# A change to a kernel

A Trainium2 kernel in raw Bass. Each change is traced through the code before it is run; then its result is given, and at the end why.

## The inputs

From the reference program:

~~~python
D_MODEL = 2048
BATCH = 1
SEQ = 256
DEPTH = 1
HEAD_DIM = 128
N_HEADS_A = 8
N_HEADS_B = 8
D_A = N_HEADS_A * HEAD_DIM
D_B = N_HEADS_B * HEAD_DIM
D_MIX = D_A + D_B
IDX_HEADS = 16
IDX_DIM = 64
DSA_TOPK_MAX = 256
MOBA_BLOCK = 256
MOBA_TOPK_MAX = 3
DSA_Q_CHUNK = 64
MOBA_Q_CHUNK = 16
RMS_EPS = 1e-6
NEG_INF = -1e30
COL_WIDTHS = [D_A, D_A, D_A, D_A,
              IDX_HEADS * IDX_DIM, IDX_DIM, IDX_HEADS,
              D_B, D_B, D_B, D_B]
D_IN = sum(COL_WIDTHS)
COL_SPLITS = [int(s) for s in np.cumsum(COL_WIDTHS)[:-1]]
CHUNK = 64
N_META = 16
D_ATTN = D_MODEL // 2
ATTN_HEADS = D_ATTN // HEAD_DIM
POOL_WINDOWS = (2, 4, 8, 16)
N_POOL_GROUPS = len(POOL_WINDOWS)
D_POOL = D_MODEL // 2
POOL_GROUP_DIM = D_POOL // N_POOL_GROUPS
D_FF = 11 * D_MODEL // 4
CONV_WIDTH = 3
Q_BLOCK = 128
EPS = 1e-6
SPLIT_SIZES = (D_ATTN, D_ATTN, D_ATTN, ATTN_HEADS, D_POOL, D_MODEL, D_MODEL)
SPLIT_IDX = tuple(int(i) for i in np.cumsum(SPLIT_SIZES)[:-1])
def setup_inputs(seed=0):
    out = dict(first_inputs(seed))
    for name, value in second_inputs(seed + 1).items():
        if name != "x":
            out[name + "_2"] = value
    return out
def setup_inputs(seed=0):
    import zlib
    import numpy as np
    out = dict(_drawn_inputs(seed))
    spreads = {}
    factors = {'b_ada': 5.698,
     'g_norm': 4.213,
     'q_norm_a': 8.0,
     'k_norm_a': 8.0,
     'k_norm_idx': 5.832,
     'q_norm_b': 8.0,
     'k_norm_b': 8.0,
     'mix_pre_g_2': 3.045,
     'mix_post_g_2': 13.31,
     'ffn_pre_g_2': 9.49,
     'ffn_conv_b_2': 10.053,
     'ffn_post_g_2': 20.787}
    for name, (base, spread) in spreads.items():
        noise = np.random.default_rng([zlib.crc32(name.encode()), seed]).standard_normal(out[name].shape)
        drawn = base * np.exp(spread * noise) if base else spread * noise
        out[name] = __import__('jax').numpy.asarray(drawn.astype(out[name].dtype))
    for name, factor in factors.items():
        out[name] = (out[name] * factor).astype(out[name].dtype)
    return out
~~~

## The kernel

This version passes the check below. Parts that the changes do not touch are left out, as marked.

~~~python
import numpy as np
from contextlib import ExitStack
import concourse.bass as bass
from concourse import mybir
FP32 = mybir.dt.float32
F32R = mybir.dt.float32r
ALU = mybir.AluOpType
ACT = mybir.ActivationFunctionType
AX = mybir.AxisListType
P = 128
D = 2048
DC = D // P
SEQ = 256
META = 16
ROWS = META + SEQ
CONV = 3
LIVE0 = META - (CONV - 1)
LIVE = ROWS - LIVE0
# ... lines 19 to 100 left out
def memory(nc, ctx, A):
    M = Memory()
    M.nc, M.A = nc, A
# ... lines 104 to 113 left out
        M.end = end
        return t
    M.raw = [put(f"raw{s}", [P, PIECE]) for s in range(SLOTS)]
    M.hi = [put(f"w_hi{s}", [P, PIECE], F32R) for s in range(SLOTS)]
    M.lo = [put(f"w_lo{s}", [P, PIECE], F32R) for s in range(SLOTS)]
    M.rT = put("rT", [P, DC * ROWS])
    act_at = at["o"]
    M.act_hi = put("act_hi", [P, DC * ROWS], F32R)
    M.act_lo = put("act_lo", [P, DC * ROWS], F32R)
    M.ada_first = put("ada_first", [P, D], offset=act_at)
    M.ident = put("ident", [P, P])
    M.ones = put("ones", [P, ROWS])
    M.c1 = put("cols1", [P, V1_N])
    M.c2 = put("cols2", [P, V2_N])
    M.cc = put("conv_cols", [P, 4 * CT])
    M.gqk = put("gain_qk", [P, 8])
    M.qsc = put("scale_qkv", [P, 6])
    M.bqkv = put("bias_qkv", [P, 24])
    M.bgate = put("bias_gates", [P, 32])
    M.silu_c = put("silu_c", [P, DC])
    M.shift = put("shift", [P, DC])
    M.gs = put("gain_scaled", [P, DC])
    M.gate = put("gate", [P, DC])
    M.slopes = put("slopes", [P, HEADS])
    M.w_idx = put("w_idx_rows", [P, 2 * IDX_HEADS])
    M.nmax = put("neg_max", [P, 4])
    M.sums = put("sums", [P, 4])
    M.rinv = put("rinv", [P, 4])
    M.ss8 = put("sumsq_parts", [P, 8])
    M.rsf = put("final_stats", [P, 8])
    M.eps = put("eps_col", [P, 1])
    M.cq = put("c_q", [P, 24])
    q0 = at["o"]
    M.region = q0
    ada_at = q0
    M.ada_x = [put(f"ada_x{s}", [P, D], offset=ada_at + s * 8192) for s in range(2)]
    M.ya_hi = put("ya_hi", [P, 8 * SEQ], F32R, ada_at)
    M.ya_lo = put("ya_lo", [P, 8 * SEQ], F32R, ada_at + 8192)
    M.ada_acc = put("ada_acc", [P, D], offset=ada_at + 16384)
    s_at = ada_at + 24576
    M.store = put("store", [P, 7 * 8 * SEQ], offset=s_at)
    store = lambda n: s_at + n * 8192
    M.x_rows = put("x_rows", [P, 2 * D], offset=store(1))
    M.meta_rows = put("meta_rows", [META, D], offset=store(3))
    M.c_rows = put("c_rows", [DC, P], offset=store(4) + 4096)
    M.vec1 = put("vec1", [V1_N, P], offset=store(4))
    M.vec2 = put("vec2", [V2_N, P], offset=store(4) + 512)
    M.vecc = put("vec_conv", [CT, 4 * P], offset=store(4) + 1024)
    M.idx_score = put("idx_score", [P, 384], offset=store(5))
    M.work = put("select_work", [P, 384], offset=store(5) + 1536)
    M.max8 = put("max8", [P, 16], offset=store(5) + 3072)
    M.kst = put("k_idx_raw", [P, SEQ], offset=store(5) + 3584)
    M.knn = put("k_idx_normed", [IDX_DIM, SEQ], offset=store(5) + 4608)
    M.dup = put("dup64", [IDX_DIM, P], offset=store(5) + 5632)
    M.relu = put("relu_logits", [P, 2 * 384], offset=store(6))
    M.qi_st = put("q_idx_staged", [P, 2 * SEQ], offset=store(6) + 3072)
    x = s_at + 7 * 8192
    M.sq = put("squares", [P, 4 * SEQ], offset=x)
    M.rs = put("rstd", [P, 4 * SEQ], offset=x + 4096)
    M.q_st = put("q_staged", [P, 2 * SEQ], offset=x + 8192)
    M.v_st = put("v_staged", [P, 2 * SEQ], offset=x + 10240)
    M.v_rows = put("v_rows", [P, 2 * SEQ], offset=x + 12288)
    M.prob = put("prob", [P, 2 * 384], offset=x + 14336)
    M.probT = put("probT", [P, 2 * 384], offset=x + 17408)
    M.dist = put("dist", [P, 384], offset=x + 20480)
    M.dist_sel = put("dist_selected", [P, 384], offset=x + 22016)
    M.k_idx = put("k_idx_twice", [P, SEQ], offset=x + 23552)
    M.qkv = put("qkv", [P, 24 * ROWS], offset=q0)
    M.pool_a = put("pool_a", [P, 8 * ROWS], offset=q0 + 8 * ROWS * 4)
    M.pool_b = put("pool_b", [P, 8 * ROWS], offset=q0 + 16 * ROWS * 4)
    g_at = q0 + 24 * ROWS * 4
    M.u = put("u", [P, 8 * ROWS], offset=g_at)
    g_at += 8 * ROWS * 4
    M.G = put("gates", [P, 32 * LIVE], offset=g_at)
    x = g_at + 32 * LIVE * 4
    M.o_hi = put("o_hi", [P, 8 * LIVE], F32R, x)
    M.o_lo = put("o_lo", [P, 8 * LIVE], F32R, x + 8 * LIVE * 4)
    x += 16 * LIVE * 4 + 64
    x = (x + 31) // 32 * 32
    M.ssum = put("sumsq", [P, ROWS], offset=x)
    M.rs2 = put("rstd2", [P, ROWS], offset=x + 1088)
    M.tmp2 = put("rstd2_tmp", [P, ROWS], offset=x + 2176)
    y = x + 3264
    M.sqr = put("squares2", [P, 4 * ROWS], offset=y)
    M.ht = put("h_part", [P, 4 * ROWS], offset=y + 4352)
    z = y
    M.prob2 = put("prob2", [P, 688], offset=z)
    M.probT2 = put("probT2", [P, 3 * LIVE], offset=z + 2752)
    M.mask2 = put("mask2", [P, 688], offset=z + 5856)
    M.q_st2 = put("q_staged2", [P, LIVE + 2], offset=z + 8608)
    M.v_st2 = put("v_staged2", [P, ROWS], offset=z + 9664)
    M.v_rows2 = put("v_rows2", [P, 3 * P], offset=z + 10752)
    M.e8 = put("head_row", [HEADS, P], offset=z + 12288)
    M.fx = put("log_f", [HEADS, 2 * ROWS], offset=z + 12800)
    M.F = put("ffn_act", [P, FC * SEQ], offset=q0)
    x = q0 + FC * SEQ * 4
    M.r_rows = put("r_rows", [P, 2 * D], offset=x)
    M.g_row = put("post_gain_rows", [P, D], offset=x + 16384)
    M.d_hi = put("down_hi", [P, 4 * SEQ], F32R, x + 24576)
    M.d_lo = put("down_lo", [P, 4 * SEQ], F32R, x + 28672)
    x += 32768
    M.gt = put("conv_gate", [P, 4 * SEQ], offset=x)
    M.gg = put("gelu_gate", [P, 4 * SEQ], offset=x + 4096)
    M.vt = put("conv_val", [P, 4 * SEQ], offset=x + 8192)
    M.y = put("y_out", [P, 2 * D], offset=act_at)
    M.acc = [nc.alloc_psum_tensor(f"acc{m}", [P, 512], FP32) for m in range(4)]
    M.X = nc.alloc_psum_tensor("psum_x", [P, 1024], FP32)
    M.Y = nc.alloc_psum_tensor("psum_y", [P, 1024], FP32)
    M.val = [M.X[:, 0:512], M.X[:, 512:1024], M.Y[:, 0:512], M.Y[:, 512:1024]]
    def sem(name):
        return ctx.enter_context(nc.semaphore(name))
    M.vec_in = sem("vec_in")
    M.c_in = sem("c_in")
    M.c_t = sem("c_t")
    M.ident_ready = sem("ident_ready")
    M.x_in = sem("x_in")
    M.consts = sem("consts")
    M.v1_t = sem("v1_t")
    M.cols = sem("cols")
    M.v2_t = sem("v2_t")
    M.silu_c_done = sem("silu_c_done")
    M.xt_ready = sem("xt_ready")
    M.xt_done = sem("xt_done")
    M.xsum = sem("xsum")
    M.ada_cols = sem("ada_cols")
    M.gate_cols = sem("gate_cols")
    M.gate_done = sem("gate_done")
    M.ss_ready = sem("ss_ready")
# ... lines 242 to 364 left out
    M.mk, n = {}, 0
    for name, chunks in (("qidx0", 16), ("out_a", 8), ("out_b", 8), ("qkv2", 16), ("attn_o", 8),
                         ("pool_w", 8), ("pool_o", 8), ("out2", 16), ("up", 16)):
        M.mk[name] = n
# ... lines 369 to 375 left out
def sp_program(M, sp):
# ... lines 377 to 392 left out
    for g in range(4):
# ... lines 394 to 399 left out
        with sp.Fori(0, DC // 4 - 1) as i:
# ... lines 401 to 464 left out
def pool_program(M, pool):
# ... lines 466 to 505 left out
    for turn, (q_tile, v_tile, vjob) in enumerate(((8, 24, "v_a"), (32, 48, "v_b"))):
# ... lines 507 to 511 left out
    def sum_squares(base, count, first=0):
        with pool.Fori(0, 3) as i:
            for b in range(4):
                pool.wait_ge(M.sq_done, base + 4 * i + b + 1)
                pool.wait_ge(M.ssum_done, count + 4 * i + b)
                pool.tensor_tensor(M.ssum[:, first:ROWS], M.ssum[:, first:ROWS],
                                   M.sqr[:, b * ROWS + first:(b + 1) * ROWS], ALU.add).then_inc(M.ssum_done, 1)
    pool.wait_ge(M.act_ready, M.mk["qkv2"])
    pool.memset(M.ssum[:, :], 0.0).then_inc(M.ssum_done, 1)
    sum_squares(0, 1)
    pool.wait_ge(M.act_ready, M.mk["qkv2"] + 16)
    for t, (c0, n, rows) in enumerate(((0, 144, P), (144, ROWS, P), (416, ROWS, 2))):
# ... lines 524 to 587 left out
def pe_program(M, pe):
# ... lines 589 to 623 left out
    transpose(M.Y[:, 1008:1024], M.c_rows[:, :], DC).then_inc(M.c_t, 1)
# ... lines 625 to 629 left out
    for k in range(DC):
# ... lines 631 to 639 left out
    sum_x(M, pe, DC - 2)
    sum_x(M, pe, DC - 1)
# ... lines 642 to 654 left out
    panel(job["qidx0"], 0, acts=M.mk["qidx0"])
# ... lines 656 to 754 left out
    def gate_cols():
        pe.wait_ge(M.ada_used[1], DC // 2)
        pe.wait_ge(M.o_done, 4)
        for m in range(DC):
# ... lines 759 to 761 left out
    for n, name in enumerate(("z_a", "z_b")):
# ... lines 763 to 773 left out
    for name in ("out_a", "out_b"):
        o = job[name]
        panel(o, 0, acts=M.mk[name])
        with pe.Fori(0, o.n - 1) as i:
            panel(o, i + 1)
    def live_sums(count, squares, first=0):
        pe.wait_ge(M.ssum_done, count)
        pe.matmul(M.X[:, 0:ROWS], ones[:, 0:P], M.ssum[:, :], start=True, stop=False)
        for b in range(4):
            pe.wait_ge(M.sq_done, squares + b + 1)
            ins = pe.matmul(M.X[:, first:ROWS], ones[:, 0:P], M.sqr[:, b * ROWS + first:(b + 1) * ROWS],
# ... lines 785 to 788 left out
    panel(q, 0, acts=M.mk["qkv2"])
# ... lines 790 to 793 left out
    def c_rows():
        pe.wait_ge(M.c_ready, 1)
        for t, n in enumerate((P, P, 2)):
# ... lines 797 to 800 left out
    def unit2(h, k_off):
        tiles = ((0, 144, P), (144, ROWS, P), (512, ROWS, 2))
        def score():
# ... lines 804 to 809 left out
            for t, (c0, n, rows) in enumerate(tiles):
# ... lines 811 to 849 left out
    panel(o, 0, acts=M.mk["attn_o"])
# ... lines 851 to 853 left out
    for j in range(4):
        pe.wait_ge(M.lo_ready[j], w.raw0 + 1)
        pe.wait_ge(M.act_ready, M.mk["pool_w"] + 2 * (j + 1))
# ... lines 857 to 870 left out
    panel(o, 0, acts=M.mk["pool_o"])
# ... lines 872 to 874 left out
    panel(o, 0, acts=M.mk["out2"])
# ... lines 876 to 878 left out
    for k in range(DC):
        pe.wait_ge(M.sq_done, 33 + k)
        ins = pe.matmul(M.X[:, 512:512 + LIVE], ones[:, 0:P], M.sqr[:, (k % 4) * ROWS:(k % 4) * ROWS + LIVE],
                        start=k == 0, stop=k == DC - 1)
        ins.then_inc(M.xsum, 1)
# ... lines 884 to 894 left out
    panel(up, 0, {1: [stream_rows(0), stream_rows(1)], 3: [stream_rows(2), stream_rows(3)],
                  5: [stream_rows(4), stream_rows(5)], 6: [stream_rows(6), stream_rows(7)]}, acts=M.mk["up"])
# ... lines 897 to 903 left out
    def down_panel(i, first=False, last=False):
        steps = [(j, (0, 1)) for j in range(down.J)]
        if last:
            steps = steps[:4] + [(j, (t,)) for t in range(2) for j in range(4, 8)]
        for j, rows in steps:
            s, kk, half = j % SLOTS, j // 2, j % 2
            pe.wait_ge(M.lo_ready[s], down.raw0 + down.turn(i, j) + 1)
            pe.wait_ge(M.dl_ready, 4 * i + kk + 1)
            for t in rows:
                for e in range(2):
                    cb = 2 * half + e
                    out = banks[t][cb][:, 0:512]
                    start, stop = first and kk == 0, last and kk == 3
                    if start and t == 0:
                        pe.wait_ge(M.acc_free[cb], down.free0[cb])
                    if start and t == 1:
                        pe.wait_ge(M.val_free[cb], up.n // 2)
                    at = kk * SEQ + t * P
                    d_hi, d_lo = M.d_hi[:, at:at + P], M.d_lo[:, at:at + P]
                    w_hi, w_lo = M.hi[s][:, e * 512:(e + 1) * 512], M.lo[s][:, e * 512:(e + 1) * 512]
                    pe.matmul(out, d_lo, w_hi, start=start, stop=False)
                    pe.matmul(out, d_hi, w_lo, start=False, stop=False)
                    ins = pe.matmul(out, d_hi, w_hi, start=False, stop=stop)
            if last and j == down.J - 1:
                ins.then_inc(M.down_done, 1)
            elif rows != (0,):
                ins.then_inc(M.used[s], 1)
    down_panel(0, first=True)
    with pe.Fori(0, down.n - 2) as i:
        down_panel(i + 1)
    down_panel(down.n - 1, last=True)
def sum_x(M, pe, k):
    pe.wait_ge(M.xt_done, k + 1)
    ins = pe.matmul(M.X[:, 512:512 + SEQ], M.ones[:, 0:P], M.sq[:, (k % 4) * SEQ:(k % 4 + 1) * SEQ],
                    start=k == 0, stop=k == DC - 1)
    ins.then_inc(M.xsum, 1)
def act_program(M, act):
    A, job = M.A, M.job
    ch = Chain(act, M.chain_a)
    def table(n):
        act.add_instruction(mybir.InstLoadActFuncSet(
            name=M.nc.get_next_instruction_name(), act_func_set_id=n,
            engine=mybir.EngineType.Activation, ins=[], outs=[]))
    up_pairs = job["up"].n // 2
    def split(job, i, j, pair=None, part=0):
        s = j % SLOTS
        act.wait_ge(M.raw_in[s], 16 * (job.raw0 + job.turn(i, j) + 1))
        at_least(act, M.used[s], job.used0[s] + (job.normal(i, j) if s == 3 else job.turn(i, j)))
        if j == 3 and job.name == "up":
            if part == 0:
                at_least(act, M.val_ready[3], pair)
            else:
                act.wait_ge(M.acc_ready[3], job.ready0[3] + pair + 1)
        elif j == 3 and job.name == "down":
            act.wait_ge(M.val_ready[3], up_pairs)
        if j == 3 and job.name != "up":
            at_least(act, M.acc_ready[3], job.ready0[3] + (0 if job.name in ("pool_w", "down") else i))
        act.activation(M.hi[s][:, 0:job.width], M.raw[s][:, 0:job.width], ACT.Copy).then_inc(M.hi_ready[s], 1)
    def panel(job, i, after={}, before={}, pair=None, part=0):
        for j in range(job.J):
            for step in before.get(j, ()):
                step()
            split(job, i, j, pair, part)
            for step in after.get(j, ()):
                step()
    def rstd(sem, count, src, dst, tmp, n, rows=P):
        act.wait_ge(sem, count)
        ch.step(act.activation(dst, src, ACT.Ln, bias=M.eps[0:rows, :], scale=1.0 / n))
        ch.step(act.activation(dst, dst, ACT.Exp, scale=-0.5))
        act.activation(tmp, dst, ACT.Square).then_inc(M.y2_ready, 1)
    def split_acts(name, chunks, src, dst, shift=None, source=0, waits=None, scale=1.0):
        def go():
            for c in chunks:
                if source is not None:
                    act.wait_ge(M.src_ready, source + c + 1)
                if waits is not None:
                    waits(c)
                if shift is None:
                    ins = act.activation(dst(c), src(c), ACT.Copy, scale=scale)
                else:
                    ins = act.activation(dst(c), src(c), ACT.Identity, bias=shift(c))
                ins.then_inc(M.ahi_ready, 1)
        return go
    def pairs(J, *args, **kw):
# ... lines 988 to 995 stand in the diff
    act.dma_start(M.meta_rows[:, :], A["meta_tokens_2"]).then_inc(M.x_in, 16)
    act.wait_ge(M.c_t, 1)
    act.activation(M.silu_c[:, :], M.Y[:, 1008:1024], ACT.Silu).then_inc(M.silu_c_done, 1)
    for row, n, src in ((V1_C, 16, A["c"]), (V1_BADA, 48, A["b_ada"]), (V1_G, 16, A["g_norm"]),
                        (V1_QA, 1, A["q_norm_a"]), (V1_KA, 1, A["k_norm_a"]),
                        (V1_QB, 1, A["q_norm_b"]), (V1_KB, 1, A["k_norm_b"])):
        act.dma_start(M.vec1[row:row + n, :], src.rearrange("a (r c) -> (a r) c", c=P)).then_inc(M.vec_in, 16)
    for half in range(2):
        act.dma_start(M.vec1[V1_KI:V1_KI + 1, half * IDX_DIM:(half + 1) * IDX_DIM],
                     A["k_norm_idx"]).then_inc(M.vec_in, 16)
    tiles = lambda v: v.rearrange("a (r c) -> (a r) c", c=P)
    for row, n, src in ((V2_PRE, 16, tiles(A["mix_pre_g_2"])), (V2_POST, 16, tiles(A["mix_post_g_2"])),
                        (V2_FFN, 16, tiles(A["ffn_pre_g_2"])), (V2_QKV, 24, tiles(A["b_in_2"][:, 0:3072])),
                        (V2_F, 1, tiles(A["b_in_2"][:, 3072:3200])),
                        (V2_UG, 40, tiles(A["b_in_2"][:, 3080:8200])), (V2_PS, 8, tiles(A["pool_scale_2"]))):
        act.dma_start(M.vec2[row:row + n, :], src).then_inc(M.v_in, 16)
    for t in range(CONV):
        act.dma_start(M.vecc[:, t * P:(t + 1) * P], tiles(A["ffn_conv_w_2"][:, t])).then_inc(M.v_in, 16)
    act.dma_start(M.vecc[:, 3 * P:4 * P], tiles(A["ffn_conv_b_2"])).then_inc(M.v_in, 16)
    act.wait_ge(M.v1_t, 1)
    act.activation(M.c1[:, :], M.Y[:, 0:V1_N], ACT.Copy).then_inc(M.cols, 1)
    act.wait_ge(M.cols, 1)
    for n, (col, f) in enumerate(((V1_QA, HD ** -0.5), (V1_KA, 1.0), (V1_QB, HD ** -0.5), (V1_KB, 1.0))):
        for t in range(2):
            act.activation(M.gqk[:, 2 * n + t:2 * n + t + 1], M.c1[:, col:col + 1], ACT.Copy, scale=f)
    table(TABLE_LN_EXP)
    for k in range(DC):
        act.wait_ge(M.xt_ready, k + 1)
        if k >= 4:
            act.wait_ge(M.xsum, k - 3)
        act.activation(M.rT[:, k * ROWS:(k + 1) * ROWS], M.acc[k % 4][:, 0:ROWS], ACT.Copy)
        act.activation(M.sq[:, (k % 4) * SEQ:(k % 4 + 1) * SEQ], M.acc[k % 4][:, META:ROWS], ACT.Square
                       ).then_inc(M.xt_done, 1)
    rstd(M.xsum, DC, M.X[:, 512:512 + SEQ], M.rs[:, 0:SEQ], M.rs[:, SEQ:2 * SEQ], D)
    act.wait_ge(M.v2_t, 1)
    act.activation(M.c2[:, :], M.Y[:, 512:512 + V2_N], ACT.Copy)
    act.activation(M.cc[:, 3 * CT:4 * CT], M.Y[:, 128:128 + CT], ACT.Copy)
    act.activation(M.cc[:, 0:3 * CT], M.Y[:, 640:640 + 3 * CT], ACT.Copy).then_inc(M.cols, 1)
    act.wait_ge(M.cols, 2)
    act.activation(M.bqkv[:, 0:8], M.c2[:, V2_QKV:V2_QKV + 8], ACT.Copy, scale=HD ** -0.5)
    act.activation(M.bqkv[:, 8:24], M.c2[:, V2_QKV + 8:V2_QKV + 24], ACT.Copy)
    ch.step(act.activation(M.bgate[:, :], M.c2[:, V2_UG + 8:V2_UG + 40], ACT.Copy, scale=0.5), wait=False)
    def hi_of(k, c0=0, n=SEQ):
        return M.act_hi[:, ROWS * k + c0:ROWS * k + c0 + n]
    def stored(job, i, tile, func=ACT.Copy, squares=None):
        def go():
            for m in range(4):
                act.wait_ge(M.acc_ready[m], job.ready0[m] + i + 1)
                dst = M.store[:, ds((tile + m) * SEQ if isinstance(tile, int) else (tile * SEQ + m * SEQ), SEQ)]
                ins = act.activation(dst, M.acc[m][:, 0:SEQ], func)
                if squares is not None:
                    if m == 0:
                        act.wait_ge(M.rs_ready, squares)
                    ins = act.activation(M.sq[:, m * SEQ:(m + 1) * SEQ], M.acc[m][:, 0:SEQ], ACT.Square)
                ins.then_inc(M.acc_free[m], 1)
        return go
    q0, strip, q1 = job["qidx0"], job["strip"], job["qidx1"]
    h = pairs(8, "qidx0", lambda c: M.sq[:, (c % 4) * SEQ:(c % 4 + 1) * SEQ], hi_of,
              shift=lambda c: M.shift[:, c:c + 1], source=0)
    panel(q0, 0, {n: [h[n]] for n in range(8)})
    panel(strip, 0, {2: [stored(q0, 0, 0)]})
    def strip_stored():
        act.wait_ge(M.acc_ready[3], strip.ready0[3] + 1)
        act.activation(M.kst[:, :], M.acc[3][:, 0:SEQ], ACT.Copy)
        act.activation(M.sq[0:IDX_DIM, 0:SEQ], M.acc[3][0:IDX_DIM, 0:SEQ], ACT.Square
                       ).then_inc(M.acc_free[3], 1)
    def k_idx_rstd():
        rstd(M.ss_ready, 1, M.Y[0:IDX_DIM, 0:SEQ], M.rs[0:IDX_DIM, 0:SEQ], M.rs[0:IDX_DIM, SEQ:2 * SEQ],
             IDX_DIM, IDX_DIM)
    def k_idx_store():
        act.wait_ge(M.kd_ready, 1)
        act.activation(M.k_idx[:, :], M.X[:, 512:512 + SEQ], ACT.Copy).then_inc(M.kidx_ready, 1)
    panel(q1, 0, {2: [strip_stored], 4: [k_idx_rstd]})
    def qk_rstd(ss, before):
        def go():
            act.wait_ge(M.norm_done, before + 1)
            rstd(M.ss_ready, ss, M.Y[:, :], M.rs[:, :], M.sq[:, :], HD)
        return go
    def relus(n):
        def go():
# ... lines 1076 to 1136 left out
    def stream_squares(base, i):
        def go():
            for m in range(4):
# ... lines 1140 to 1144 left out
                act.activation(M.sqr[:, m * ROWS:(m + 1) * ROWS], src, ACT.Square).then_inc(M.sq_done, 1)
# ... lines 1146 to 1189 left out
    def exps2(h):
        def go():
            act.wait_ge(M.nm2_ready, h + 1)
            for t, (c0, n, rows) in enumerate(tiles2):
                part = M.prob2[0:rows, c0:c0 + n]
                ins = act.activation(part, part, ACT.Exp, bias=M.nmax[0:rows, t:t + 1],
                                     accum_out=M.sums[0:rows, t:t + 1])
            ins.then_inc(M.e2_ready, 1)
        return go
    def probs_a2(h):
        def go():
            act.wait_ge(M.pt2_ready, h + 1)
            at_least(act, M.o2_ready, h)
            act.activation(M.probT2[:, 0:LIVE], M.X[:, 0:LIVE], ACT.Copy)
            act.activation(M.probT2[0:16, 2 * LIVE:2 * LIVE + 130], M.X[0:16, LIVE:LIVE + 130], ACT.Copy
                           ).then_inc(M.pt2_a, 1)
        return go
    def out2_stored(h):
        def go():
            act.wait_ge(M.o2_ready, h + 1)
            act.activation(M.qkv[:, ds(h * ROWS, LIVE)], M.Y[:, 512:512 + LIVE], ACT.Copy
                           ).then_inc(M.o2_done, 1)
        return go
    table(TABLE_EXP_TANH)
    panel(g2, 0, {2: [u_stored(1)], 5: [exps2(0)], 7: [probs_a2(0)]})
    with act.Fori(0, g2.n - 2) as i:
        panel(g2, i + 1, {2: [out2_stored(i), gates_stored(i)], 5: [exps2(i + 1)], 7: [probs_a2(i + 1)]})
    ao, pw, ao3, po, o2 = job["attn_o"], job["pool_w"], job["attn_o3"], job["pool_o"], job["out2"]
    def o_done(c):
        act.wait_ge(M.o2_done, c + 1)
    oh = pairs(4, "attn_o", lambda c: M.qkv[:, c * ROWS:c * ROWS + LIVE],
               lambda c: M.o_hi[:, c * LIVE:(c + 1) * LIVE], source=None, waits=o_done)
    panel(g2, g2.n - 1, {2: [out2_stored(6), gates_stored(6)], 3: [oh[0]], 4: [oh[1]], 5: [exps2(7)],
                         6: [oh[2]], 7: [probs_a2(7)]})
    panel(ao, 0, {2: [out2_stored(7), oh[3], gates_stored(7), lambda: table(TABLE_LN_EXP)]})
    panel(ao, 1)
    def d_done(c):
        act.wait_ge(M.d_done, c // 2 + 1)
    yp = M.qkv[:, 0:8 * ROWS]
    def pooled_stored(n):
        def go():
            act.wait_ge(M.used[n], pw.used0[n] + 1)
            for e in range(2):
                m = 2 * n + e
                act.activation(yp[:, m * ROWS:m * ROWS + LIVE], M.acc[m % 4][:, 0:LIVE], ACT.Copy,
                               scale=M.c2[:, V2_PS + m:V2_PS + m + 1]).then_inc(M.acc_free[m % 4], 1)
        return go
    panel(ao, 2, {3: [split_acts("pool_w", range(8), lambda c: M.u[:, c * ROWS + LIVE0:(c + 1) * ROWS],
                                 lambda c: hi_of(c, 0, LIVE), source=None, waits=d_done)]})
    panel(pw, 0, {3: [pooled_stored(0), pooled_stored(1)]})
    def yp_done(c):
        act.wait_ge(M.acc_free[c % 4], pw.free0[c % 4] + c // 4 + 1)
    ph = pairs(4, "pool_o", lambda c: yp[:, c * ROWS:c * ROWS + LIVE],
               lambda c: hi_of(8 + c, 0, LIVE), source=None, waits=yp_done)
    panel(ao3, 0, {1: [pooled_stored(2), pooled_stored(3)], 2: ph[0:2], 3: ph[2:4]})
    panel(po, 0)
    with act.Fori(0, po.n - 2) as i:
        panel(po, i + 1)
    def m_done(c):
        act.wait_ge(M.m_sum, c + 1)
        if c >= 8:
            act.wait_ge(M.m_sum, 16)
    mx = pairs(8, "out2", lambda c: M.G[:, c * LIVE:(c + 1) * LIVE],
               lambda c: hi_of(c, 0, LIVE), source=None, waits=m_done, scale=0.5)
    panel(po, po.n - 1, {n: [mx[n]] for n in range(4)})
    panel(o2, 0, {3: mx[4:6], 4: [mx[6]], 5: [mx[7]]})
    def mixed_stored(i):
        def go():
            for m in range(4):
                act.wait_ge(M.acc_ready[m], o2.ready0[m] + i + 1)
                act.activation(M.G[:, ds((16 + 4 * i + m) * LIVE if isinstance(i, int) else
                                         i * 4 * LIVE + (16 + m) * LIVE, LIVE)], M.acc[m][:, 0:LIVE], ACT.Copy,
                               scale=M.c2[:, ds(4 * i + m + V2_POST, 1)])
                act.wait_ge(M.ssum_done, 4 * i + m + 11)
                ins = act.activation(M.sqr[:, m * ROWS + LIVE0:(m + 1) * ROWS], M.acc[m][:, 0:LIVE], ACT.Square)
                ins.then_inc(M.acc_free[m], 1)
                act.wait_ge(M.acc_free[m], o2.free0[m] + i + 1)
                act.sem_inc(M.sq_done, 1)
        return go
    with act.Fori(0, o2.n - 1) as i:
# ... lines 1270 to 1276 stand in the diff
                act.wait_ge(M.r_pool, 1)
            if c >= 4:
                act.wait_ge(M.xsum, DC + c - 3)
            act.activation(M.sqr[:, (c % 4) * ROWS:(c % 4) * ROWS + LIVE],
                           M.rT[:, c * ROWS + LIVE0:(c + 1) * ROWS], ACT.Square).then_inc(M.sq_done, 1)
    def rows_stored(n):
        def go():
            act.wait_ge(M.rr_t, n + 1)
            act.activation(M.r_rows[:, n * 512:(n + 1) * 512], M.val[n % 4], ACT.Copy
                           ).then_inc(M.rr_done, 1)
        return go
    first = spread(([mixed_stored(3)],
                            [live_rstd(M.ss_ready, 11, M.X[:, LIVE0:ROWS], LIVE0, LIVE), new_squares,
                             live_rstd(M.xsum, 2 * DC, M.X[:, 512:512 + LIVE], LIVE0, LIVE)]),
                        "up", ht(LIVE), lambda c: hi_of(c, 0, LIVE), source=48)
    first[5] = [*first[5], rows_stored(0), rows_stored(1)]
    first[7] = [*first[7], rows_stored(2), rows_stored(3)]
    panel(up, 0, first, pair=0)
    def conv_first(i, part, dst):
        def go():
            if part == 0:
                at_least(act, M.gg_ready, i)
            else:
                at_least(act, M.F_ready, i)
            for m in range(4):
                if part == 0:
                    act.wait_ge(M.acc_ready[m], up.ready0[m] + i + 1)
                else:
                    act.wait_ge(M.val_ready[m], i + 1)
                tile = i * 4 + (part * FC + m)
                act.activation(dst[:, m * SEQ:(m + 1) * SEQ], (M.acc, M.val)[part][m][:, CONV - 1:LIVE], ACT.Identity,
                               scale=M.cc[:, ds(tile + 2 * CT, 1)], bias=M.cc[:, ds(tile + 3 * CT, 1)]
                               ).then_inc(M.cv_ready, 1)
        return go
    def gelu(i):
        def go():
            act.wait_ge(M.acc_free[3], up.free0[3] + i + 1)
            at_least(act, M.F_ready, i)
            act.activation(M.gg[:, :], M.gt[:, :], ACT.Gelu_apprx_tanh).then_inc(M.gg_ready, 1)
        return go
    panel(up, 1, {1: [rows_stored(4), rows_stored(5)], 2: [rows_stored(6), rows_stored(7), conv_first(0, 0, M.gt)],
                  3: [gelu(0)]}, pair=0, part=1)
    def pair_of_panels(i):
        panel(up, 2 * i, {2: [conv_first(i - 1, 1, M.vt)]}, pair=i, part=0)
        panel(up, 2 * i + 1, {2: [conv_first(i, 0, M.gt)], 3: [gelu(i)]}, pair=i, part=1)
    pair_of_panels(1)
    with act.Fori(0, up_pairs - 2) as i:
        pair_of_panels(i + 2)
    def down_act(i, kk):
        def go():
            act.wait_ge(M.F_ready, i + 1)
            at_least(act, M.used[(2 * kk + 1) % 4],
                     0 if isinstance(i, int) and i == 0 else
                     down.used0[(2 * kk + 1) % 4] + 2 * i - 1 + kk // 2)
            act.activation(M.d_hi[:, kk * SEQ:(kk + 1) * SEQ], M.F[:, ds(i * 4 * SEQ + kk * SEQ, SEQ)], ACT.Copy
                           ).then_inc(M.dh_ready, 1)
        return go
    mk = lambda i: {2 * kk: [down_act(i, kk)] for kk in range(4)}
    panel(down, 0, {2: [conv_first(10, 1, M.vt)]}, mk(0))
    with act.Fori(0, down.n - 1) as i:
        panel(down, i + 1, {}, mk(i + 1))
    table(TABLE_LN_EXP)
    for t in range(2):
        act.wait_ge(M.down_done, t + 1)
        for c in range(4):
            n = 4 * t + c
            ins = act.activation(M.F[:, n * 512:(n + 1) * 512], (M.acc, M.val)[t][c][:, 0:512], ACT.Square,
                                 accum_out=M.ss8[:, n:n + 1])
        ins.then_inc(M.fin_ss, 1)
        act.wait_ge(M.fin_v, t + 1)
        ch.step(act.activation(M.rsf[:, 2 + t:3 + t], M.rsf[:, t:t + 1], ACT.Ln))
        ch.step(act.activation(M.rsf[:, 2 + t:3 + t], M.rsf[:, 2 + t:3 + t], ACT.Exp, scale=-0.5))
        act.activation(M.rsf[:, 4 + t:5 + t], M.rsf[:, 2 + t:3 + t], ACT.Square).then_inc(M.fin_ls, 1)
def dve_program(M, dve):
    job = M.job
    ch = Chain(dve, M.chain_v)
    store = M.store
    def stt(out, in0, scalar, in1, op0, op1):
        return dve.scalar_tensor_tensor(out, in0, scalar, in1, op0, op1)
    def split(job, i, j):
        s = j % SLOTS
        dve.wait_ge(M.hi_ready[s], job.hi0 + job.turn(i, j) + 1)
        dve.tensor_tensor(M.lo[s][:, 0:job.width], M.raw[s][:, 0:job.width],
                          M.hi[s][:, 0:job.width].bitcast(FP32), ALU.subtract).then_inc(M.lo_ready[s], 1)
    def panel(job, i, after={}, before={}):
        for j in range(job.J):
            for step in before.get(j, ()):
                step()
            split(job, i, j)
            for step in after.get(j, ()):
                step()
    def refine(count, n, src, dst, tmp):
        dve.wait_ge(M.y2_ready, count)
        ch.step(stt(tmp, src, n * EPS, tmp, ALU.add, ALU.mult))
        ch.step(dve.tensor_scalar(tmp, tmp, -0.5 / n, 1.5, ALU.mult, ALU.add))
        dve.tensor_tensor(dst, dst, tmp, ALU.mult).then_inc(M.rs_ready, 1)
        dve.wait_ge(M.rs_ready, count)
    def pairs(J, name, make, low):
        def mk(n):
            def go():
                if make is not None:
                    for c in (2 * n, 2 * n + 1):
                        if c >= 4:
                            dve.wait_ge(M.act_ready, M.mk[name] + c - 3)
                        make(c)
                for c in (2 * n, 2 * n + 1):
                    dve.wait_ge(M.ahi_ready, M.mk[name] + c + 1)
                    low(c).then_inc(M.act_ready, 1)
            return go
# ... lines 1386 to 1393 stand in the diff
    ch.step(dve.memset(M.ada_first[:, :], 0.0), wait=False)
    ch.step(dve.memset(M.ada_acc[:, :], 0.0))
    dve.wait_ge(M.consts, 1)
    dve.wait_ge(M.silu_c_done, 1)
    for g in range(4):
        part = ada_sums(M, g)
        def rows_summed(i):
            for s in range(SLOTS):
                dve.wait_ge(M.raw_in[s], 16 * (i + 4 * g + 1))
                if s > 0:
                    dve.wait_ge(M.lo_ready[s - 1], i + 4 * g + 1)
                else:
                    at_least(dve, M.lo_ready[3], i + 4 * g)
                stt(part, M.raw[s][:, :], M.silu_c[:, ds(4 * i + s, 1)], part, ALU.mult, ALU.add
                    ).then_inc(M.lo_ready[s], 1)
        rows_summed(0)
        with dve.Fori(0, DC // 4 - 1) as i:
            rows_summed(i + 1)
    dve.wait_ge(M.cols, 1)
    refine(1, D, M.X[:, 512:512 + SEQ], M.rs[:, 0:SEQ], M.rs[:, SEQ:2 * SEQ])
    dve.wait_ge(M.ada_cols, 4)
    ch.step(dve.tensor_tensor(M.shift[:, :], M.X[:, 0:DC], M.c1[:, V1_BADA:V1_BADA + DC], ALU.add), wait=False)
    ch.step(dve.tensor_tensor(M.gs[:, :], M.X[:, DC:2 * DC], M.c1[:, V1_BADA + DC:V1_BADA + 2 * DC], ALU.add))
    ch.step(stt(M.gs[:, :], M.gs[:, :], 1.0, M.c1[:, V1_G:V1_G + DC], ALU.add, ALU.mult))
    def gate_sum(b, turn, k, waited=False):
        def go():
            dve.wait_ge(M.ada_in[b], 16 * (turn + 1))
            at_least(dve, M.ada_used[1 - b], turn + b)
            stt(M.ada_acc[:, :], M.ada_x[b][:, :], M.silu_c[:, ds(k, 1)], M.ada_acc[:, :], ALU.mult, ALU.add
                ).then_inc(M.ada_used[b], 1)
        return go
    def h_chunk(c):
        stt(sq(c), M.rT[:, c * ROWS + META:(c + 1) * ROWS], M.gs[:, c:c + 1], M.rs[:, 0:SEQ],
            ALU.mult, ALU.mult).then_inc(M.src_ready, 1)
    h = pairs(8, "qidx0", h_chunk, lambda c: stt(
        part_lo(c), sq(c), M.shift[:, c:c + 1], part_hi(c), ALU.add, ALU.subtract))
    panel(job["qidx0"], 0, {n: [h[n]] for n in range(8)})
    panel(job["strip"], 0)
    def gate_cleared():
        ch.step(dve.memset(M.ada_acc[:, :], 0.0))
    def k_idx():
        dve.wait_ge(M.kw_ready, 1)
        for t in range(2):
            dve.tensor_scalar(M.w_idx[:, t * IDX_HEADS:(t + 1) * IDX_HEADS],
                              M.X[:, t * P + IDX_DIM:t * P + IDX_DIM + IDX_HEADS],
                              IDX_HEADS ** -0.5, 0.0, ALU.mult, ALU.add)
        r = slice(0, IDX_DIM)
        refine(2, IDX_DIM, M.Y[r, 0:SEQ], M.rs[r, 0:SEQ], M.rs[r, SEQ:2 * SEQ])
        stt(M.knn[:, :], M.kst[r, :], M.c1[r, V1_KI:V1_KI + 1], M.rs[r, 0:SEQ], ALU.mult, ALU.mult
            ).then_inc(M.norm_done, 1)
    panel(job["qidx1"], 0, {2: [gate_cleared], 3: [gate_sum(0, 0, 0)], 5: [k_idx], 6: [gate_sum(1, 0, 1)]})
    def qk_norm(count, at, gain):
        def go():
            refine(count, HD, M.Y[:, :], M.rs[:, :], M.sq[:, :])
            part = store[:, ds(at, 4 * SEQ)]
            stt(part, part, M.gqk[:, ds(gain, 1)], M.rs[:, :], ALU.mult, ALU.mult).then_inc(M.norm_done, 1)
        return go
    def index_sum(u, tile, first=False):
        def go():
            if first:
                dve.wait_ge(M.score_zero, 1)
            dve.wait_ge(M.rl_ready, 2 * u + tile + 1)
            for half in range(2):
                ch.wait()
                for t in range(2):
                    n = (t + 1) * P
                    part = M.idx_score[:, t * P:t * P + n]
                    col = t * IDX_HEADS + 2 * tile + half
                    ins = stt(part, M.relu[:, half * 384 + t * P:half * 384 + t * P + n],
                              M.w_idx[:, ds(4 * u + col, 1)], part, ALU.mult, ALU.add)
                    if half == 0 or t == 0:
                        ch.step(ins, wait=False)
                    else:
                        ins.then_inc(M.rl_used, 1)
            dve.wait_ge(M.rl_used, 2 * u + tile + 1)
        return go
    a, b = job["qk_a"], job["qk_b"]
    panel(a, 0, {3: [gate_sum(0, 1, 2)], 5: [index_sum(0, 0, True)], 6: [gate_sum(1, 1, 3)],
                 7: [index_sum(0, 1)]})
    with dve.Fori(0, a.n - 1) as i:
# ... lines 1474 to 1530 left out
    def gate():
        dve.wait_ge(M.gate_cols, 1)
        dve.tensor_tensor(M.gate[:, :], M.Y[:, 512:512 + DC], M.c1[:, V1_BADA + 2 * DC:V1_BADA + 3 * DC], ALU.add
# ... lines 1534 to 1596 left out
    def hooks2(h):
        def softmax_in():
# ... lines 1599 to 1602 left out
            for t, (x, p, n, rows) in enumerate(tiles2):
# ... lines 1604 to 1606 left out
            for t, (x, p, n, rows) in enumerate(tiles2):
# ... lines 1608 to 1610 left out
        def softmax_out():
            dve.wait_ge(M.e2_ready, h + 1)
            ch.step(dve.reciprocal(M.rinv[:, 0:3], M.sums[:, 0:3]))
            for t, (x, p, n, rows) in enumerate(tiles2):
# ... lines 1615 to 1648 left out
    def pooled_low():
        for c in range(8):
            dve.wait_ge(M.ahi_ready, M.mk["pool_w"] + c + 1)
# ... lines 1652 to 1706 left out
    mk = lambda i: {2 * kk: [down_low(i, kk)] for kk in range(4)}
    panel(down, 0, {2: [taps(10, 1, M.vt)]}, mk(0))
    with dve.Fori(0, down.n - 1) as i:
        panel(down, i + 1, {}, mk(i + 1))
# ... lines 1711 to 1769 left out
~~~

## The check

Each version is built for the chip and then run in the instruction-level simulator with its race detector on. The run must end, and the outputs must be finite and agree with the reference within bounds. A version can fail by a data race, a semaphore race, a deadlock, NaN or inf, wrong values, a read of memory that it has not written, or a refusal by the build. The simulator fills memory that was never written with NaN and refuses most reads of bytes that still belong to an earlier tile.

## Change 1, to the kernel above

~~~diff
--- before.py
+++ after.py
@@ -988,8 +988,7 @@
         return [split_acts(args[0], (2 * n, 2 * n + 1), *args[1:], **kw) for n in range(J)]
     def spread(tail, *args, **kw):
         mk = pairs(8, *args, **kw)
-        return {2: tail[0], 3: [*tail[1], mk[0], mk[1]], 4: [mk[2]], 5: [mk[3]], 6: [mk[4]],
-                7: [mk[5], mk[6], mk[7]]}
+        return {2: tail[0], 3: [*tail[1], *mk[0:3]], 4: [mk[3]], 5: [mk[4]], 6: [mk[5]], 7: mk[6:8]}
     x = A["x"].rearrange("a (t p) d -> p (a t) d", p=P)
     for t in range(2):
         act.dma_start(M.x_rows[:, t * D:(t + 1) * D], x[:, t]).then_inc(M.x_in, 16)
@@ -1270,7 +1269,7 @@
         panel(o2, i + 1, {2: [mixed_stored(i)]})
     up, down = job["up"], job["down"]
     def new_squares():
-        for c in range(DC):
+        for c in (*range(8), *range(12, DC), *range(8, 12)):
             if c < 12:
                 act.wait_ge(M.r_upd, c // 4 + 1)
             else:
@@ -1386,8 +1385,7 @@
         return [mk(n) for n in range(J)]
     def spread(tail, *args):
         steps = pairs(8, *args)
-        return {2: tail[0], 3: [*tail[1], steps[0], steps[1]], 4: [steps[2]], 5: [steps[3]], 6: [steps[4]],
-                7: [steps[5], steps[6], steps[7]]}
+        return {2: tail[0], 3: [*tail[1], *steps[0:3]], 4: [steps[3]], 5: [steps[4]], 6: [steps[5]], 7: steps[6:8]}
     sq = lambda c: M.sq[:, (c % 4) * SEQ:(c % 4 + 1) * SEQ]
     part_hi = lambda k, n=SEQ: M.act_hi[:, ROWS * k:ROWS * k + n].bitcast(FP32)
     part_lo = lambda k, n=SEQ: M.act_lo[:, ROWS * k:ROWS * k + n]
~~~

### Trace

1. The hunks, in order.
   - Hunk 1 (ACT `spread`): step 3 of an eight-step panel gets the pair steps 0, 1 and 2 instead of 0 and 1. Steps 4, 5 and 6 get pairs 3, 4 and 5; step 7 gets pairs 6 and 7. Semaphores: `src_ready`, `ahi_ready`. Buffers: `act_hi` and its sources.
   - Hunk 2 (ACT `new_squares`): the visiting order of `c` becomes 0..7, 12..15, 8..11. Semaphores: `r_upd`, `r_pool`, `xsum`, `sq_done`. Buffers: four `sqr` slots chosen by `c % 4`, and `rT`.
   - Hunk 3 (DVE `spread`): the same regrouping as hunk 1. Semaphores: `act_ready`, `src_ready`, `ahi_ready`.

2. Hunk 1, types and coverage. `pairs` returns a list of eight functions on ACT, so `*mk[0:3]` gives three steps and `mk[6:8]` is a list of two. Pairs 0..7 each appear once, in ascending order. The later lines `first[5] = [*first[5], ...]` and `first[7] = [*first[7], ...]` still unpack lists. No step is lost.

3. Hunks 1 and 3 together: can ACT and DVE block each other?
   - ACT's pair 2 (chunks 4 and 5) waits `src_ready` for `source + 5` and `source + 6`, which DVE produces in its own pair 2. DVE runs that pair after its split of `j = 3`.
   - That split waits `hi_ready[3]`, which ACT increments in its split of `j = 3`, before its step-3 hooks. The producer is therefore not behind the consumer.
   - DVE's `make(4)` waits `act_ready >= mk + 1`, met by its own pair 0; `make(5)` waits for `mk + 2`, also from pair 0.
   - At the other end, DVE pair 7 makes chunk 14 after waiting for `mk + 11`, given by pair 5 in step 6.
   - ACT's split of `j = 4` needs `used[0]` from PE. Moving a pair from step 7 to an earlier step supplies PE's chunks no later than before. These two hunks close.

4. Hunk 2, the PE side. The printed consumer is:
   - `for k in range(DC): pe.wait_ge(M.sq_done, 33 + k)`, then a matmul on `M.sqr[:, (k % 4) * ROWS:...]`, then `ins.then_inc(M.xsum, 1)`.
   - Position `p` in ACT's order is consumed as `k = p`. The new order gives slots 0,1,2,3 at every four positions, since 12..15 and 8..11 both have `c % 4` equal to 0..3. PE reads the right slot at each trip, and the sum does not depend on chunk order. The addressing closes.

5. Hunk 2, base values.
   - `sum_x` increments `xsum` once for each of 16 chunks, and `rstd(M.xsum, DC, ...)` waits for 16. The final `live_rstd(M.xsum, 2 * DC, ...)` waits for 32, which matches 16 plus 16 from the loop. At entry `xsum` is 16.
   - PE's first trip needs `sq_done` 33. The earlier squares make 32: 16 from the stream, matching `sum_squares(0, 1)`, and 16 from `mixed_stored`. At entry `sq_done` is 32, so PE's trip `k` needs the (k+1)-th new square.

6. Hunk 2, the guard by hand. The line is `if c >= 4: act.wait_ge(M.xsum, DC + c - 3)`, which goes by the value of `c`, not by position.
   - Position 0, `c = 0`: no `xsum` wait; `sq_done` becomes 33.
   - Position 4, `c = 4`: waits 17, given by PE trip 0. `sq_done` becomes 37.
   - Position 7, `c = 7`: waits 20, given by trip 3. `sq_done` becomes 40.
   - Position 8, `c = 12`: waits `16 + 12 - 3 = 25`.

   Can `xsum` reach 25 here? With eight squares issued, `sq_done` is 40. PE trips 0..7 need 33..40 and raise `xsum` to 24. Trip 8 needs `sq_done >= 41`, the ninth square, and that is the instruction ACT holds behind its wait for 25. In the former order `c = 8` stood here and waited for 21, already given by trip 4.

7. Could anything else break the circle? PE is in its own program order: trip 8 comes before `panel(up, 0, ...)`, so no later PE work can run. ACT's queue is strict FIFO by the Trainium skill's TensorE page, so the squares of `c = 8..11`, placed after, cannot run ahead. A further `xsum` or `sq_done` increment from the omitted lines would contradict the exact totals of 32 and 33 + k that the printed waits use. The circle stays: ACT waits for PE trip 8, and PE trip 8 waits for ACT.

8. The remaining point in hunk 2, `r_pool` being waited on before `r_upd` reaches 3, depends on producers in omitted lines, but it is not needed for the verdict.

9. Weighing: the regrouping in hunks 1 and 3 holds. The reordered squares meet a guard one above what PE can give, on every schedule, before anything later can go wrong. The forecast is a deadlock between ACT at `c = 12` (`xsum >= 25`) and PE at `k = 8` (`sq_done >= 41`).

Verdict before the run: it deadlocks (chance of passing: 3 in 100).

### Result

The version deadlocked.

~~~text
DeadlockException: Deadlock detected!
simulate(): machine quiescent with 41 timeline(s) still parked — deadlock:
  core 0 I-11400: parked on SemWait { wait: SyncWait { sync_type: semaphore, id: 112, ant_name: Some("xsum"), wait_mode: sem_ge_imm, wait_value: Some(25), wait_reg: None }, receive_overhead_ns: 8 }
  core 0 I-13886: parked on SemWait { wait: SyncWait { sync_type: semaphore, id: 117, ant_name: Some("y2_ready"), wait_mode: sem_ge_imm, wait_value: Some(13), wait_reg: None }, receive_overhead_ns: 7 }
  core 0 I-14523: parked on SemWait { wait: SyncWait { sync_type: semaphore, id: 196, ant_name: Some("lo_ready0"), wait_mode: sem_ge_reg, wait_value: None, wait_reg: Some("SP_tmp_1264") }, receive_overhead_ns: 0 }
  core 0 I-1776: parked on SemWait { wait: SyncWait { sync_type: semaphore, id: 166, ant_name: Some("gg_ready"), wait_mode: sem_ge_reg, wait_value: None, wait_reg: Some("Pool_tmp_1773") }, receive_overhead_ns: 8 }
  core 0 I-8082: parked on SemWait { wait: SyncWait { sync_type: semaphore, id: 145, ant_name: Some("sq_done"), wait_mode: sem_ge_imm, wait_value: Some(41), wait_reg: None }, receive_overhead_ns: 29 }
[cut]
~~~

## Trying a fix

Step 6 found this fault: ACT is parked on `xsum` 25 at `c = 12`, the ninth position, and PE on `sq_done` 41 at `k = 8`. The guard must count positions, so the changed visiting order can stay. The printed message is cut.

~~~diff
--- before.py
+++ after.py
@@ -1270,11 +1270,11 @@
     up, down = job["up"], job["down"]
     def new_squares():
-        for c in (*range(8), *range(12, DC), *range(8, 12)):
+        for n, c in enumerate((*range(8), *range(12, DC), *range(8, 12))):
             if c < 12:
                 act.wait_ge(M.r_upd, c // 4 + 1)
             else:
                 act.wait_ge(M.r_pool, 1)
-            if c >= 4:
-                act.wait_ge(M.xsum, DC + c - 3)
+            if n >= 4:
+                act.wait_ge(M.xsum, DC + n - 3)
             act.activation(M.sqr[:, (c % 4) * ROWS:(c % 4) * ROWS + LIVE],
                            M.rT[:, c * ROWS + LIVE0:(c + 1) * ROWS], ACT.Square).then_inc(M.sq_done, 1)
~~~

At position 8 ACT now waits for `xsum` 21, given by PE trip 4, the last reader of slot 0. The last wait is 28, and the totals stay 32. Each chunk keeps its `r_upd` or `r_pool` wait. The remaining risk is that the left-out producer of `r_pool` depends on later work, or that the regrouped pairs hide a fault behind this one; both look unlikely. Chance of passing: 90 in 100.

The patched version passed the check.

The run confirms that the guard by position ends the deadlock, though no chip ran the patched version. The patch cures the fault, adds no order beyond the four-slot reuse and gives up no part of the change. The forecast's worry about `r_pool` was already answered: ACT had passed `act.wait_ge(M.r_pool, 1)` when it parked. The regrouping in hunks 1 and 3 was not tested alone. No other place needs mending: `c % 4` still picks PE's slot, because whole groups of four moved.

## Why change 1 failed

A guard on reused slots has to count the consumer's finished trips, and PE adds one to `xsum` per trip, so its threshold follows the position in the loop. Before the change `range(DC)` made `c` the position, which kept the guard right. A chip would hang too (not run): the debugging page of the Trainium skill lists unsatisfiable semaphore waits as a cause of hangs.

The trace in hindsight. Step 6 decided it, and its arithmetic holds. One remark in step 5 is false: sixteen stream squares do not match `sum_squares(0, 1)`. Its `pool.Fori(0, 3)` makes three trips of four, as the end is exclusive (`act.Fori(0, po.n - 2)` stands between panel 0 and panel `po.n - 1`), so it takes twelve squares. That the stream makes sixteen rests on left-out lines, but the total of 32 stands: `33 + k` is printed and the failing run agrees. Step 8 left `r_pool` open. `act.wait_ge(M.r_pool, 1)` stands before the `xsum` wait, so the stop at the latter shows that it was met. The patched version keeps the regrouped `spread` and passed, which supports steps 2 and 3.

To carry over. When a loop that recycles slots is reordered, check whether each semaphore threshold counts positions or chunk numbers. Recompute the threshold at each position where the two differ. One above what the consumer can have signalled by then deadlocks; one too low, with no other wait covering it, lets a slot be overwritten before it has been read.
